# A change to a kernel

A Trainium2 kernel in Tile. Each change is traced through the code before it is run; then its result is given, and at the end why.

## The inputs

From the reference program:

~~~python
D_MODEL = 2048
BATCH = 1
SEQ = 256
DEPTH = 2
HEAD_DIM = 64
SGU_WIDTH = D_MODEL // 2
N_SGU_HEADS = SGU_WIDTH // HEAD_DIM
SGU_HEAD_DIM = SGU_WIDTH // N_SGU_HEADS
CHUNK = 128
ATTN_WIDTH = D_MODEL - SGU_WIDTH
N_Q_HEADS = ATTN_WIDTH // HEAD_DIM
N_KV_HEADS = 4
GROUP = N_Q_HEADS // N_KV_HEADS
WINDOW = 128
BLOCK = 128
NUM_BUCKETS = 32
MAX_DISTANCE = 128
IN_WIDTH = 2 * SGU_WIDTH + N_Q_HEADS * HEAD_DIM + 2 * N_KV_HEADS * HEAD_DIM
D_FF = -(-8 * D_MODEL // (3 * 256)) * 256
EPS = 1e-6
NEG_INF = -1e30
kernel_name = "hybrid_sgu_swa_sink_trunk"
_drawn_inputs = setup_inputs
def setup_inputs(seed: int = 0) -> dict:
    key = jax.random.key(seed)
    ks = jax.random.split(key, 20)
    f32 = jnp.float32
    nrm = lambda k, shape, sc: jax.random.normal(k, shape, f32) * sc
    gain = lambda k, shape: 1.0 + 0.02 * jax.random.normal(k, shape, f32)
    return {
        "x": jax.random.normal(ks[0], (BATCH, SEQ, D_MODEL), f32),
        "rel_bias": nrm(ks[1], (NUM_BUCKETS, N_Q_HEADS), 0.1),
        "norm1_g": gain(ks[2], (DEPTH, D_MODEL)),
        "w_in": nrm(ks[3], (DEPTH, D_MODEL, IN_WIDTH), D_MODEL ** -0.5),
        "sgu_norm_g": gain(ks[4], (DEPTH, N_SGU_HEADS, SGU_HEAD_DIM)),
        "sgu_w": nrm(ks[5], (DEPTH, N_SGU_HEADS, CHUNK, CHUNK), CHUNK ** -0.5),
        "sgu_b": gain(ks[6], (DEPTH, N_SGU_HEADS, CHUNK)),
        "q_norm_g": gain(ks[7], (DEPTH, HEAD_DIM)),
        "k_norm_g": gain(ks[8], (DEPTH, HEAD_DIM)),
        "sinks": nrm(ks[9], (DEPTH, N_Q_HEADS), 0.5),
        "out_norm_a": gain(ks[10], (DEPTH, SGU_WIDTH)),
        "out_norm_b": gain(ks[11], (DEPTH, ATTN_WIDTH)),
        "w_out": nrm(ks[12], (DEPTH, D_MODEL, D_MODEL), D_MODEL ** -0.5),
        "norm2_g": gain(ks[13], (DEPTH, D_MODEL)),
        "w_gate": nrm(ks[14], (DEPTH, D_MODEL, D_FF), D_MODEL ** -0.5),
        "w_up": nrm(ks[15], (DEPTH, D_MODEL, D_FF), D_MODEL ** -0.5),
        "w_down": nrm(ks[16], (DEPTH, D_FF, D_MODEL), D_FF ** -0.5),
    }
def setup_inputs(seed=0):
    import zlib
    import numpy as np
    out = dict(_drawn_inputs(seed))
    spreads = {}
    factors = {'sgu_norm_g': 7.437,
     'sgu_b': 4.959,
     'q_norm_g': 4.72,
     'k_norm_g': 4.646,
     'out_norm_a': 3.962,
     'out_norm_b': 3.755,
     'norm2_g': 3.852,
     'sinks': 5.55}
    for name, (base, spread) in spreads.items():
        noise = np.random.default_rng([zlib.crc32(name.encode()), seed]).standard_normal(out[name].shape)
        drawn = base * np.exp(spread * noise) if base else spread * noise
        out[name] = __import__('jax').numpy.asarray(drawn.astype(out[name].dtype))
    for name, factor in factors.items():
        out[name] = (out[name] * factor).astype(out[name].dtype)
    return out
~~~

## The kernel

This version passes the check below.

~~~python
import itertools
import math
from contextlib import ExitStack
import numpy as np
import concourse.bass as bass
import concourse.tile as tile
from concourse import mybir
from concourse.masks import make_identity
from concourse._compat import with_exitstack
F32 = mybir.dt.float32
F32R = mybir.dt.float32r
BF16 = mybir.dt.bfloat16
AF = mybir.ActivationFunctionType
ALU = mybir.AluOpType
AX = mybir.AxisListType
PSUM = bass.MemoryType.PSUM
P = 128
D = 2048
SEQ = 256
NTOK = SEQ // P
L = 2
HD = 64
NH = 16
NKV = 4
GRP = NH // NKV
WIN = 128
NBUCKET = 32
MAXDIST = 128
SW = 1024
DFF = 5632
NB = 512
KT = D // P
EPS = 1e-6
NEG = -1e30
NI = 3584 // NB
NFF = DFF // NB
ND = D // NB
S_BLOCKS = (1, 2, 3, 4, 5, 6, 7, 8, 9, 10)
GU_BLOCKS = tuple(b for b in range(NFF) if b not in S_BLOCKS)
CHUNK = (2, 3)
ACT_TILES = 8
HALVES = 30 * len(S_BLOCKS)
STD_UNITS = 8 * NFF + 16 * len(GU_BLOCKS)
TAIL = 16
WARM = 12
UNIT_AT = ((8, 11, 14, 17, 20, 24), (8, 11, 14, 17, 21, 25))
KV_NORM = (31, 0)
KV_T = (8, 6)
V_NORM = ((12, 2), (0, 0))
U_GATED = ((1, 1), (1, 1))
Q_PACE = (1.5, 1)
GAP = (4.5, 2.5)
Q_STEPS = 30
Q_FROM = 8
Q_UNITS = (20, 24)
Q1_AT = 6
Q_T = (((4, 6), (6, 9)), ((4, 6), (4, 7)))
SPATIAL_AT = (((8, 10), (9, 11)), ((6, 9), (7, 10)))
U_AT = (((5, 8), (2, 4)), ((3, 7), (2, 3)))
END_AT = (((22, 26), (30, 32)), ((22, 27), (31, 33)))
S_OUT = (False, True)
EXT_A_WAIT = 0.5
FF_FIRST = 5
EXT_AT = (6.5, 8, 11, 13, 16, 18, 21.5, 24)
MASK_AFTER = ((5, 5), (4, 4))
GATE_LOAD = ((24, 29), (5, 15))
PARTS = (
    "a0 a0 a1 a1 a0 a0 a1 a1 a2 a2 a2 a2 a3 a3 a3 a3 b0 b0 b1 b1 b0 b0 b1 b1 b2 b2 b2 b2 b3 b3 b3 b3",
    "a0 a0 s a0 s a0 a1 s a1 s a1 s a1 s b0 s b0 s b0 s b0 s b1 s b1 s b1 s b1 s b2 b2 b2 b2 b3 b3 b3 b3",
)
C_G1 = 0
C_G2 = C_G1 + KT
C_GA = C_G2 + KT
C_GB = C_GA + KT // 2
C_SB = C_GB + KT // 2
C_SK = C_SB + NH
C_QG = C_SK + NH
C_KG = C_QG + 1
C_L = C_KG + 1
@with_exitstack
def trunk(ctx, tc, x, xt, w_in, w_q, w_out, w_oa, w_gate, w_up, w_down, sgu_w, sgu_g, consts,
          band, out):
    nc = tc.nc
    cp = ctx.enter_context(tc.tile_pool(name="cp", bufs=1))
    wp = ctx.enter_context(tc.tile_pool(name="wp", bufs=1))
    tp = ctx.enter_context(tc.tile_pool(name="tp", bufs=8))
    zp = ctx.enter_context(tc.tile_pool(name="zp", bufs=8))
    ap = ctx.enter_context(tc.tile_pool(name="ap", bufs=2))
    sp = ctx.enter_context(tc.tile_pool(name="sp", bufs=4))
    pa = ctx.enter_context(tc.tile_pool(name="pa", bufs=5, space=PSUM))
    pd = ctx.enter_context(tc.tile_pool(name="pd", bufs=2, space=PSUM))
    pm = ctx.enter_context(tc.tile_pool(name="pm", bufs=1, space=PSUM))
    def f(t):
        return t.bitcast(F32)
    def raw_load(src, parts=1):
        raw = wp.tile([P, 2, NB], F32, tag="raw", name="raw", bufs=8)
        n = 2 // parts
        for i in range(parts):
            nc.sync.dma_start(raw[:, i * n : (i + 1) * n, :], src[:, i * n : (i + 1) * n, :])
        return raw
    def split2(raw):
        wh = wp.tile([P, 2, NB], F32R, tag="wh", name="wh", bufs=5)
        wl = wp.tile([P, 2, NB], F32R, tag="wl", name="wl", bufs=4)
        step = 2 if clock[0] > 1 else 1
        for j in range(0, 2, step):
            src = raw[:, j : j + step, :]
            nc.scalar.copy(wh[:, j : j + step, :], src)
            nc.vector.tensor_tensor(
                wl[:, j : j + step, :], src, f(wh[:, j : j + step, :]), ALU.subtract
            )
        return wh, wl
    clock = [0]
    serial = itertools.count()
    pending = []
    def later(delay, fn):
        pending.append((clock[0] + delay, next(serial), fn))
    def tick(w=1.0):
        clock[0] += w
        due = sorted((e for e in pending if e[0] <= clock[0]), key=lambda e: e[:2])
        pending[:] = [e for e in pending if e[0] > clock[0]]
        for e in due:
            e[2]()
    def new_acc(pool=pa, tag="acc"):
        return [pool.tile([P, NB], F32, tag=tag, name=f"{tag}{t}") for t in range(NTOK)]
    turns = itertools.count()
    solo = [False]
    few = [False]
    def small_ps(shape, name):
        if solo[0]:
            return pm.tile(shape, F32, tag="sm", name=name)
        homes = ((pm, "sm"), (pd, "dacc"), (pd, "dacc"), (pa, "acc"))
        pool, tag = homes[next(turns) % (3 if few[0] else 4)]
        return pool.tile(shape, F32, tag=tag, name=name)
    def mm3(acc, ah, al, wh, wl, first, last, again=False):
        nc.tensor.matmul(acc, ah, wh, start=first, stop=False, skip_group_check=again)
        nc.tensor.matmul(acc, ah, wl, start=False, stop=False, skip_group_check=again)
        nc.tensor.matmul(acc, al, wh, start=False, stop=last, skip_group_check=again)
    def unit(src, acts, acc, first, last, again=False):
        raw = raw_load(src, 2 if clock[0] < 4 else 1)
        wh, wl = split2(raw)
        for j in range(2):
            act, aj = acts[j]
            for t in range(NTOK):
                ts = slice(t * P, (t + 1) * P)
                mm3(
                    acc[t], act[:, 0, aj, ts], act[:, 1, aj, ts], wh[:, j, :], wl[:, j, :],
                    first and j == 0, last and j == 1, again,
                )
        tick()
    def product(srcs, pairs, *pool):
        acc = new_acc(*pool)
        n = len(srcs)
        for i, src in enumerate(srcs):
            unit(src, [(pairs[i], 0), (pairs[i], 1)], acc, i == 0, i == n - 1)
            yield
        return acc
    def run(steps, each=lambda: None):
        while True:
            try:
                next(steps)
            except StopIteration as e:
                return e.value
            each()
    cst = cp.tile([P, L, C_L], F32, tag="cst", name="cst")
    nc.sync.dma_start(cst, consts)
    junk = zp.tile([P, NB], BF16, tag="z", name="junk")
    nc.vector.memset(junk, 1.0)
    heat = small_ps([P, NB], "heat")
    for i in range(WARM):
        nc.tensor.matmul(heat, junk[:, :P], junk, start=i == 0, stop=i == WARM - 1)
    mhalf = cp.tile([P, 16], F32, tag="mhalf", name="mhalf")
    nc.vector.memset(mhalf, -0.5)
    tab = cp.tile([P, 16], F32, tag="tab", name="tab")
    nc.scalar.activation(tab, mhalf, AF.Gelu)
    ident = cp.tile([P, P], F32, tag="ident", name="ident")
    make_identity(nc, ident)
    def small(shape, name):
        return sp.tile(shape, F32, tag=name, name=name)
    anchor = [None]
    def inv_rms(ss, n, width):
        ms = small([P, n], f"ms{n}")
        nc.vector.tensor_scalar(ms, ss, 1.0 / width, EPS, ALU.mult, ALU.add)
        r = small([P, n], f"ir{n}")
        anchor[0] = nc.gpsimd.tensor_tensor(r, ms, mhalf[:, :n], ALU.pow)
        return r
    def split_gain(ps, lay, col, tag):
        pair = tp.tile([P, 2, 2, SEQ], F32R, tag=tag, name=tag)
        for j in range(2):
            g = cst[:, lay, col + j : col + j + 1]
            nc.scalar.activation(pair[:, 0, j, :], ps[:, j, :], AF.Copy, scale=g)
            nc.vector.scalar_tensor_tensor(
                pair[:, 1, j, :], ps[:, j, :], g, f(pair[:, 0, j, :]), ALU.mult, ALU.subtract
            )
        return pair
    def transpose_pair(blocks, ps=None):
        ps = small_ps([P, 2, SEQ], "ps_t") if ps is None else ps
        for j in range(2):
            for t in range(NTOK):
                nc.tensor.transpose(
                    ps[:, j, t * P : (t + 1) * P], blocks[t][:, j * P : (j + 1) * P], ident
                )
        return ps
    def sum_sq(dst, src):
        void = zp.tile([P, NB], BF16, tag="z", name="void")
        nc.scalar.activation(void[:, : src.free_size()], src, AF.Square, accum_out=dst)
    def finish_rms(ss, width):
        tot = small([P, NTOK], "tot")
        nc.vector.tensor_reduce(tot, ss, AX.X, ALU.add)
        r = inv_rms(tot, NTOK, width)
        return [r[:, t : t + 1] for t in range(NTOK)]
    def head_inv(zs, n, then, gap=1.5):
        sqs = []
        for z in zs:
            sq = zp.tile([P, NB], F32, tag="z", name="sq")
            nc.scalar.activation(sq[:, : n * HD], z, AF.Square)
            sqs.append(sq)
        def power():
            ss = small([P, NTOK * n], f"hs{n}")
            for t, sq in enumerate(sqs):
                nc.vector.tensor_reduce(
                    ss[:, t * n : (t + 1) * n],
                    sq[:, : n * HD].rearrange("p (h d) -> p h d", d=HD), AX.X, ALU.add,
                )
            r = inv_rms(ss, NTOK * n, HD)
            later(gap, lambda: then([r[:, t * n : (t + 1) * n] for t in range(NTOK)]))
        later(1, power)
    def bc(a, n):
        return a.unsqueeze(2).to_broadcast([P, a.shape[1], n])
    xres = cp.tile([P, NTOK, D], F32, tag="xres", name="xres")
    pairs1 = []
    ss1 = small([P, NTOK, ND], "ss4")
    def gained(ps, lay, col):
        g = zp.tile([P, 2, SEQ], F32, tag="z", name="g")
        for j in range(2):
            nc.scalar.activation(
                g[:, j, :], ps[:, j, :], AF.Copy, scale=cst[:, lay, col + j : col + j + 1]
            )
        return g
    def extend(g, pool, tag, ext, wait=1, e=None):
        q = g.rearrange("p j (t c) -> p (j t) c", t=NTOK)
        e = zp.tile([P, 4, P], F32, tag="z", name="e") if e is None else e
        nc.vector.tensor_tensor(
            e[:, 0:2, :], q[:, 0::3, :], q[:, 1:2, :].to_broadcast([P, 2, P]), ALU.subtract
        )
        nc.vector.scalar_tensor_tensor(
            e[:, 2, :], e[:, 0, :], -1.0, q[:, 3, :], ALU.mult, ALU.subtract
        )
        nc.vector.scalar_tensor_tensor(
            e[:, 3, :], e[:, 2, :], -1.0, q[:, 2, :], ALU.mult, ALU.subtract
        )
        def split():
            x = pool.tile([P, 2, 4, P], F32R, tag=tag, name="ext", bufs=8)
            nc.scalar.copy(x[:, 0], e)
            nc.vector.tensor_tensor(x[:, 1], e, f(x[:, 0]), ALU.subtract)
            ext.append(x)
        later(wait, split)
    def combine(ps, lay, col, ext):
        g = gained(ps, lay, col)
        pair = tp.tile([P, 2, 2, SEQ], F32R, tag="hT", name="hT")
        nc.scalar.copy(pair[:, 0], g)
        nc.vector.tensor_tensor(pair[:, 1], g, f(pair[:, 0]), ALU.subtract)
        extend(g, ap, "big", ext)
        return pair
    def combine_a(ps, lay, col, ext):
        ge = tp.tile([P, 2, NB], F32, tag="hT", name="ge")
        g = ge[:, 0].rearrange("p (j c) -> p j c", j=2)
        for j in range(2):
            nc.scalar.activation(
                g[:, j, :], ps[:, j, :], AF.Copy, scale=cst[:, lay, col + j : col + j + 1]
            )
        pair = tp.tile([P, 2, 2, SEQ], F32R, tag="aT", name="aT")
        nc.scalar.copy(pair[:, 0], g)
        nc.vector.tensor_tensor(pair[:, 1], g, f(pair[:, 0]), ALU.subtract)
        extend(g, tp, "hT", ext, EXT_A_WAIT, ge[:, 1].rearrange("p (n c) -> p n c", n=4))
        return pair
    def seven(src, pairs, ext, out, end=lambda sg: None, soon=False, by_dma=(), put_off=False):
        bank = [pa.tile([P, NB], F32, tag="acc", name=f"m{i}") for i in range(5)]
        def s_unit(raw, m, i, op, first, last):
            wh, wl = split2(raw)
            for j in range(2):
                ah, al = (op(2 * i + j, h) for h in range(2))
                mm3(
                    bank[m], ah, al, wh[:, j, :], wl[:, j, :], first and j == 0,
                    last and j == 1, m in (0, 2),
                )
            tick(0.5)
        def a_op(k, t):
            return lambda p, h: pairs[p][:, h, k, t * P : (t + 1) * P]
        def e_op(n):
            return lambda p, h: ext[p][:, h, n, :]
        kept = []
        before = []
        for i in range(4):
            b11 = raw_load(src(0, 0, i))
            b12 = raw_load(src(0, 1, i))
            b22 = raw_load(src(1, 1, i))
            t2 = ap.tile([P, 2, NB], F32, tag="spt", name="t2", bufs=4)
            first, last = i == 0, i == 3
            s_unit(b11, 0, i, a_op(0, 0), first, last)
            yield
            if soon and first:
                s_unit(b22, 4, i, e_op(3), first, last)
                yield
            nc.vector.tensor_tensor(b11, b11, b12, ALU.add)
            nc.vector.tensor_tensor(t2, b11, b22, ALU.add)
            if i in by_dma:
                nc.gpsimd.dma_start(b12, src(1, 1, i), accum_op=ALU.add)
            s_unit(b11, 1, i, e_op(1), first, last)
            yield
            if i not in by_dma:
                nc.vector.tensor_tensor(b12, b12, b22, ALU.add)
            s_unit(t2, 3, i, e_op(2), first, last)
            anchor[0] = nc.gpsimd.dma_start(t2, src(1, 0, i), accum_op=ALU.add)
            yield
            if before:
                s_unit(*before.pop())
                yield
            if not (soon and first):
                s_unit(b22, 4, i, e_op(3), first, last)
                yield
            kept.append(t2)
            if put_off and i in by_dma and not last:
                before.append((b12, 2, i, e_op(0), first, last))
                continue
            s_unit(b12, 2, i, e_op(0), first, last)
            yield
        m0, c12, c21, c22 = (
            zp.tile([P, NB], F32, tag="z", name=v) for v in ("m0", "c12", "c21", "c22")
        )
        nc.scalar.copy(m0, bank[0])
        nc.vector.tensor_tensor(m0, bank[3], m0, ALU.add)
        yield
        def add(out, x, y):
            nc.vector.tensor_tensor(out, x, y, ALU.add)
        steps = {
            0: lambda: add(c21, bank[2], m0),
            1: lambda: (nc.scalar.copy(bank[2], c21), add(c12, bank[1], m0)),
            2: lambda: (add(c22, bank[1], c21), add(c12, bank[4], c12)),
            5: lambda: out(0, bank[0], m0, c12),
        }
        for i in range(8):
            if i < 4:
                s_unit(raw_load(src(1, 0, i)), 0, i, a_op(1, 0), False, i == 3)
            else:
                s_unit(kept[i - 4], 2, i - 4, a_op(1, 1), False, i == 7)
            yield
            steps.get(i, lambda: None)()
        later(1, lambda: out(1, bank[2], c21, c22))
        end([m0, c21])
        yield
    def seven_low(src, pairs, ext, out):
        def half(raw, acc, op, i, first=False, stop=False):
            wh, wl = split2(raw)
            for j in range(2):
                ah, al = (op(2 * i + j, h) for h in range(2))
                mm3(
                    acc, ah, al, wh[:, j, :], wl[:, j, :], first and i + j == 0,
                    stop and i + j == 2, not first,
                )
            tick(0.5)
        def a_op(k, t):
            return lambda p, h: pairs[p][:, h, k, t * P : (t + 1) * P]
        def e_op(n):
            return lambda p, h: ext[p][:, h, n, :]
        def bank(name):
            return pa.tile([P, NB], F32, tag="acc", name=name)
        def held(name):
            return tp.tile([P, 2, NB], F32, tag="hT", name=name)
        x, y, s = [], [], []
        acc0 = bank("l0")
        for i in range(2):
            x.append(raw_load(src(0, 0, i)))
            y.append(held("ys"))
            nc.sync.dma_start(y[i], src(0, 1, i))
            b22 = raw_load(src(1, 1, i))
            s.append(held("ss"))
            half(x[i], acc0, a_op(0, 0), i, True, True)
            yield
            nc.vector.tensor_tensor(x[i], x[i], y[i], ALU.add)
            nc.vector.tensor_tensor(s[i], x[i], b22, ALU.add)
            anchor[0] = nc.gpsimd.dma_start(y[i], src(1, 1, i), accum_op=ALU.add)
        acc1 = bank("l1")
        nc.scalar.copy(acc1, acc0)
        for i in range(2):
            half(s[i], acc1, e_op(2), i, False, True)
            anchor[0] = nc.gpsimd.dma_start(s[i], src(1, 0, i), accum_op=ALU.add)
            yield
        mp = wp.tile([P, 2, NB], F32, tag="raw", name="mp", bufs=8)
        nc.scalar.copy(mp[:, 0], acc1)
        acc2 = bank("l2")
        for i in range(2):
            half(y[i], acc2, e_op(0), i, True, True)
            yield
        nc.scalar.copy(mp[:, 1], acc2)
        for i in range(2):
            half(raw_load(src(1, 0, i)), acc0, a_op(1, 0), i, False, True)
            yield
        out(0, 0, acc0, 1)
        for i in range(2):
            half(x[i], acc1, e_op(1), i, False, True)
            yield
        nc.vector.tensor_tensor(mp[:, 1], acc1, mp[:, 1], ALU.add)
        for i in range(2):
            half(s[i], acc2, a_op(1, 1), i, False, True)
            yield
            if i == 0:
                out(1, 1, mp[:, 1], -1)
        nc.vector.tensor_tensor(mp[:, 0], acc2, mp[:, 0], ALU.add)
        for i in range(2):
            half(raw_load(src(1, 1, i)), acc1, e_op(3), i, False, True)
            yield
            if i == 0:
                out(0, 1, mp[:, 0], 1)
        out(1, 0, acc1, -1)
    def q_product(lay, pairs, ext):
        q = {"k": 0}
        q["steps"] = seven(
            lambda r, c, i: w_q[lay, c, i, r], pairs, ext, lambda *a: q["out"](*a),
            soon=True, by_dma=range(4 if lay == 0 else 0),
        )
        return q
    def q_to(q, share):
        while q["k"] < min(share, 1) * Q_STEPS:
            solo[0] = True
            next(q["steps"])
            q["k"] += 1
            solo[0] = q["k"] < Q_STEPS
    ext1 = []
    xrs = [None]
    def first_pair(p, pairs=pairs1, ext=ext1):
        if p % 2 == 0:
            xrs[0] = ap.tile([P, 4, SEQ], F32, tag="big", name="xr", bufs=8)
        xr = xrs[0][:, 2 * (p % 2) : 2 * (p % 2) + 2, :]
        nc.sync.dma_start(xr, xt[:, 2 * p : 2 * p + 2, :])
        pairs.append(split_gain(xr, 0, C_G1 + 2 * p, "hT"))
        at = EXT_AT[p] - clock[0]
        later(at, lambda: extend(gained(xr, 0, C_G1 + 2 * p), tp, "aT", ext, 2))
    def load_x(t, h, ss=ss1):
        c = slice(h * D // 2, (h + 1) * D // 2)
        nc.sync.dma_start(xres[:, t, c], x[t * P : (t + 1) * P, c])
        for n in range(2 * h, 2 * h + 2):
            sum_sq(ss[:, t, n : n + 1], xres[:, t, n * NB : (n + 1) * NB])
    for p in range(2):
        first_pair(p)
    for p in range(2, KT // 2):
        later(p - 1, lambda p=p: first_pair(p))
    for i in range(2 * NTOK):
        later(7 + 2.5 * i, lambda i=i: load_x(i // 2, i % 2))
    now_q = q_product(0, pairs1, ext1)
    for lay in range(L):
        layer = {}
        def begin(lay=lay, layer=layer, ss1=ss1):
            layer["rstd1"] = finish_rms(ss1, D)
            nsink = small([P, NH], "nsink")
            nc.vector.tensor_scalar(nsink, cst[:, lay, C_SK : C_SK + NH], -1.0, None, ALU.mult)
            layer["nsink"] = nsink
            nr = small([P, NTOK], "nr")
            layer["nrstd1"] = [nr[:, t : t + 1] for t in range(NTOK)]
            def negate():
                for t in range(NTOK):
                    nc.vector.tensor_scalar(
                        layer["nrstd1"][t], layer["rstd1"][t], -1.0, None, ALU.mult
                    )
            later(4, negate)
        zkv = []
        kT = zp.tile([P, 2, SEQ], F32, tag="z", name="kT")
        def kv_norm(acc, lay=lay, layer=layer, zkv=zkv, kT=kT):
            kd = []
            zz = ap.tile([P, NTOK, NB], F32, tag="big", name="zkv", bufs=8)
            for t in range(NTOK):
                zkv.append(zz[:, t])
                if lay > 0:
                    nc.scalar.activation(zz[:, t], acc[t], AF.Copy, scale=layer["rstd1"][t])
                else:
                    nc.scalar.copy(zz[:, t], acc[t])
            def scaled(inv):
                for t in range(NTOK):
                    k = zp.tile([P, NKV, HD], F32, tag="z", name="k")
                    kin = zkv[t][:, : NKV * HD].rearrange("p (h d) -> p h d", d=HD)
                    nc.vector.tensor_tensor(k, kin, bc(inv[t], HD), ALU.mult)
                    kd.append(k.rearrange("p h d -> p (h d)"))
            def to_T():
                ps = transpose_pair(kd)
                nc.scalar.activation(kT, ps, AF.Copy, scale=cst[:, lay, C_KG : C_KG + 1])
            def norm():
                if lay == 0:
                    for t in range(NTOK):
                        nc.scalar.mul(zkv[t], zkv[t], layer["rstd1"][t])
                head_inv([z[:, : NKV * HD] for z in zkv], NKV, scaled, GAP[lay])
                later(KV_T[lay], to_T)
            later(KV_NORM[lay], norm)
        qT = [
            ap.tile([P, 4, SEQ], F32, tag="big", name=f"qT{b}", bufs=8) for b in range(2)
        ]
        qz = ([], [])
        def q_out(t, psum, z, c, layer=layer, qz=qz):
            nc.scalar.activation(z, psum, AF.Copy, scale=layer["rstd1"][t])
            qz[0].append(z)
            qz[1].append(c)
        def q_norm(b, lay=lay, layer=layer, qT=qT, qz=qz):
            qn = qz[b]
            if b == 1:
                for t in range(NTOK):
                    nc.scalar.mul(qn[t], qn[t], layer["nrstd1"][t])
            def scaled(inv):
                for t in range(NTOK):
                    z3 = qn[t].rearrange("p (h d) -> p h d", d=HD)
                    nc.vector.tensor_tensor(z3, z3, bc(inv[t], HD), ALU.mult)
            head_inv(qn, 8, scaled)
            def to_T(c):
                ps = transpose_pair([qn[t][:, 2 * c * P : (2 * c + 2) * P] for t in range(NTOK)])
                nc.scalar.activation(
                    qT[b][:, 2 * c : 2 * c + 2, :], ps, AF.Copy,
                    scale=cst[:, lay, C_QG : C_QG + 1],
                )
            for c in range(2):
                later(Q_T[lay][b][c], lambda c=c: to_T(c))
        ssb = small([P, NTOK, 2], "ssb")
        ob = {}
        bias = {}
        pairs_b = [None] * NKV
        def load_bias(g, bias=bias):
            bt = ap.tile([P, GRP, SEQ], F32, tag="big", name="bias", bufs=8)
            nc.gpsimd.dma_start(bt, band[g])
            bias[g] = bt
        def attend(gp, t, i0, n, zkv=zkv, kT=kT, qT=qT, ob=ob, bias=bias, layer=layer):
            nk = (t + 1) * P
            nh = 2 * n
            isl = slice(i0, i0 + n)
            nsink = layer["nsink"].rearrange("p (g i) -> p g i", i=GRP)[:, 2 * gp : 2 * gp + 2, isl]
            s = ap.tile([P, 2, n, nk], F32, tag="spt", name="s", bufs=4)
            ps = [small_ps([P, n, nk], f"ps_s{r}") for r in range(2)]
            for i in range(n):
                for r in range(2):
                    rows = slice(HD * r, HD * r + HD)
                    nc.tensor.matmul(
                        ps[r][:, i, :], qT[gp][rows, i0 + i, t * P : (t + 1) * P], kT[rows, gp, :nk],
                        start=True, stop=True,
                    )
            for r in range(2):
                nc.vector.scalar_tensor_tensor(
                    s[:, r], ps[r], 1.0 / math.sqrt(HD), bias[2 * gp + r][:, isl, SEQ - nk :],
                    ALU.mult, ALU.add,
                )
            def row(name):
                return small([P, 2 * GRP], name)[:, :nh].rearrange("p (r i) -> p r i", r=2)
            m, nm, es, den, rden = (row(v) for v in ("m", "nm", "es", "den", "rden"))
            nc.vector.tensor_reduce(m, s, AX.X, ALU.max)
            nc.vector.scalar_tensor_tensor(nm, m, -1.0, nsink, ALU.mult, ALU.min)
            nc.vector.tensor_tensor(es, nm, nsink, ALU.subtract)
            def exps():
                for r in range(2):
                    for i in range(n):
                        nc.scalar.activation(
                            s[:, r, i], s[:, r, i], AF.Exp, bias=nm[:, r, i : i + 1],
                            accum_out=den[:, r, i : i + 1],
                        )
                nc.scalar.activation(es, es, AF.Exp)
            s8 = s.rearrange("p r i (b k) -> p (r i b) k", k=P)
            pts = []
            def turn():
                pt = ap.tile([P, 8, P], F32, tag="spt", name="pt", bufs=4)
                pts.append(pt)
                for half in range(2):
                    pst = small_ps([P, 4, P], "ps_p")
                    for i in range(4):
                        nc.tensor.transpose(pst[:, i, :], s8[:, 4 * half + i, :], ident)
                    nc.scalar.copy(pt[:, 4 * half : 4 * half + 4], pst)
            def weigh():
                pt = pts[0]
                nc.vector.tensor_tensor(rden, den, es, ALU.add)
                nc.vector.reciprocal(rden, rden)
                pv = small_ps([P, 2, n, HD], "ps_v")
                for r in range(2):
                    cols = slice((NKV + 2 * gp + r) * HD, (NKV + 2 * gp + r + 1) * HD)
                    for i in range(n):
                        for b in range(t + 1):
                            nc.tensor.matmul(
                                pv[:, r, i], pt[:, (r * n + i) * (t + 1) + b, :], zkv[b][:, cols],
                                start=b == 0, stop=b == t,
                            )
                if (gp, t) not in ob:
                    ob[gp, t] = zp.tile([P, NB], F32, tag="z", name="ob")
                o4 = ob[gp, t].rearrange("p (r i d) -> p r i d", r=2, d=HD)[:, :, isl]
                nc.vector.tensor_tensor(
                    o4, pv, rden.unsqueeze(3).to_broadcast([P, 2, n, HD]), ALU.mult
                )
            later(1, exps)
            later(2.95, turn)
            later(5, weigh)
        def attend_end(gp, r, lay=lay, ob=ob, ssb=ssb, pairs_b=pairs_b):
            if r == 0:
                for t in range(NTOK):
                    sum_sq(ssb[:, t, gp : gp + 1], ob[gp, t])
            g = 2 * gp + r
            ps = transpose_pair([ob[gp, t][:, r * 2 * P : (r + 1) * 2 * P] for t in range(NTOK)])
            pairs_b[g] = split_gain(ps, lay, C_GB + 2 * g, "aT")
        gate = {}
        wms = {}
        def gate_load(b, lay=lay, wms=wms):
            wm = ap.tile([P, 8, P], F32, tag="big", name="wm", bufs=8)
            with tc.issue_after(anchor[0].ins):
                nc.gpsimd.dma_start(wm, sgu_w[lay, :, 8 * b : 8 * b + 8, :])
            wms[b] = wm
            def mask():
                with tc.issue_after(anchor[0].ins):
                    nc.gpsimd.affine_select(
                        out=wm, in_=wm, pattern=[[0, 8], [1, P]], compare_op=ALU.is_ge, fill=0.0,
                        base=0, channel_multiplier=-1,
                    )
            later(MASK_AFTER[lay][b], mask)
        def v_gate(b, acc, lay=lay, layer=layer, gate=gate, wms=wms):
            gb = zp.tile([P, NB], F32, tag="z", name="gb")
            nc.scalar.dma_start(gb, sgu_g[lay, b * NB : (b + 1) * NB].partition_broadcast(P))
            v = ap.tile([P, NTOK, NB], F32, tag="big", name="v", bufs=8)
            vh = v.rearrange("p c (h d) -> p h c d", d=HD)
            gate[b] = v
            def spatial(half):
                hs = slice(4 * half, 4 * half + 4)
                ps = small_ps([P, 4, NTOK, HD], "ps_g")
                for h in range(4):
                    nc.tensor.matmul(
                        ps[:, h], wms[b][:, 4 * half + h, :], vh[:, 4 * half + h],
                        start=True, stop=True,
                    )
                sb = cst[:, lay, C_SB + 8 * b + 4 * half : C_SB + 8 * b + 4 * half + 4]
                for t in range(NTOK):
                    nc.vector.tensor_tensor(vh[:, hs, t], ps[:, :, t], bc(sb, HD), ALU.add)
            for t in range(NTOK):
                nc.scalar.activation(v[:, t], acc[t], AF.Gelu, scale=layer["rstd1"][t])
            def scaled(inv):
                for t in range(NTOK):
                    v3 = v[:, t].rearrange("p (h d) -> p h d", d=HD)
                    nc.vector.tensor_tensor(v3, v3, bc(inv[t], HD), ALU.mult)
                    nc.vector.tensor_tensor(v[:, t], v[:, t], gb, ALU.mult)
            def norm():
                head_inv([v[:, t] for t in range(NTOK)], 8, scaled, GAP[lay])
                for half in range(2):
                    later(SPATIAL_AT[lay][b][half], lambda half=half: spatial(half))
            if V_NORM[lay][b]:
                later(V_NORM[lay][b], norm)
            else:
                norm()
        ssa = small([P, NTOK, 2], "ssa")
        pairs_a = []
        ext_a = []
        def u_gated(b, acc, lay=lay, layer=layer, gate=gate, ssa=ssa, pairs_a=pairs_a, ext_a=ext_a):
            us = []
            for t in range(NTOK):
                u = zp.tile([P, NB], F32, tag="z", name="u")
                nc.scalar.activation(u, acc[t], AF.Gelu, scale=layer["rstd1"][t])
                us.append(u)
            def gated():
                for t, u in enumerate(us):
                    nc.vector.tensor_tensor(u, u, gate[b][:, t], ALU.mult)
            def squares():
                for t, u in enumerate(us):
                    sum_sq(ssa[:, t, b : b + 1], u)
            later(U_GATED[lay][b], gated)
            later(U_GATED[lay][b] + 1, squares)
            def to_T(c):
                ps = transpose_pair([us[t][:, 2 * c * P : (2 * c + 2) * P] for t in range(NTOK)])
                if S_OUT[lay]:
                    pairs_a.append(combine_a(ps, lay, C_GA + 4 * b + 2 * c, ext_a))
                else:
                    pairs_a.append(split_gain(ps, lay, C_GA + 4 * b + 2 * c, "aT"))
            for c in range(2):
                later(U_AT[lay][b][c], lambda c=c: to_T(c))
        def norm_block(n, ss, pairs, lay, col, ext=None):
            def to_T(c):
                lo = n * NB + 2 * c * P
                ps = pm.tile([P, 2, SEQ], F32, tag="sm", name="ps_n")
                transpose_pair([xres[:, t, lo : lo + 2 * P] for t in range(NTOK)], ps)
                at = col + 4 * n + 2 * c
                pairs.append(
                    split_gain(ps, lay, at, "hT") if ext is None else combine(ps, lay, at, ext)
                )
            for c in range(2):
                later(2 + c, lambda c=c: to_T(c))
            for t in range(NTOK):
                sum_sq(ss[:, t, n : n + 1], xres[:, t, n * NB : (n + 1) * NB])
        def block(nb, *pool, lay=lay, pairs=pairs1):
            return product([w_in[lay, nb, c] for c in range(KT // 2)], pairs, *pool)
        now_q["out"] = q_out
        count = [ND * 2 if lay > 0 else -Q_FROM]
        def with_q(q=now_q, count=count, lay=lay):
            count[0] += 1
            if count[0] > 0:
                q_to(q, (count[0] / Q_UNITS[lay]) ** Q_PACE[lay])
        later(1 if lay > 0 else 18, begin)
        beside = (pd, "dacc")
        kv_norm(run(block(4, *(beside if lay > 0 else ())), with_q))
        later(GATE_LOAD[lay][0], lambda gate_load=gate_load: gate_load(0))
        later(GATE_LOAD[lay][1], lambda gate_load=gate_load: gate_load(1))
        v_gate(0, run(block(2, *beside), with_q))
        if lay == 0:
            v_gate(1, run(block(3, *beside), with_q))
        if lay == 0:
            acc_u = product([w_in[lay, 0, c] for c in range(KT // 2)], pairs1, *beside)
            for _ in range(Q_UNITS[0] - 16):
                next(acc_u)
                with_q()
        later(1, lambda q_norm=q_norm: q_norm(0))
        later(Q1_AT, lambda q_norm=q_norm: q_norm(1))
        for g in range(2):
            load_bias(g)
        units = [(gp, t, i0, n) for gp in range(2) for t, i0, n in ((0, 0, GRP), (1, 0, 2), (1, 2, 2))]
        for i, (gp, t, i0, n) in enumerate(units):
            at = UNIT_AT[lay][i]
            later(at, lambda gp=gp, t=t, i0=i0, n=n, attend=attend: attend(gp, t, i0, n))
            if i == 2:
                for g in range(2, NKV):
                    later(at, lambda g=g, load_bias=load_bias: load_bias(g))
        for gp in range(2):
            for r in range(2):
                later(END_AT[lay][gp][r], lambda gp=gp, r=r, attend_end=attend_end: attend_end(gp, r))
        rstds = {}
        def finish_mixed(kind, ss, lay=lay, rstds=rstds):
            rstds[kind] = finish_rms(ss, SW)
            if kind == "a" and S_OUT[lay]:
                na = small([P, NTOK], "na")
                def negate():
                    for t in range(NTOK):
                        nc.vector.tensor_scalar(
                            na[:, t : t + 1], rstds["a"][t], -1.0, None, ALU.mult
                        )
                later(3, negate)
                rstds["na"] = [na[:, t : t + 1] for t in range(NTOK)]
        later(END_AT[lay][1][0] + 1, lambda ssb=ssb, finish_mixed=finish_mixed: finish_mixed("b", ssb))
        if lay > 0:
            v_gate(1, run(block(3)))
        for b in range(2):
            u_gated(b, run(acc_u if lay == 0 and b == 0 else block(b)))
        later(3, lambda ssa=ssa, finish_mixed=finish_mixed: finish_mixed("a", ssa))
        ss2 = small([P, NTOK, ND], "ss4")
        pairs2 = []
        ext2 = []
        def part(kind, n, rstds=rstds):
            pairs, base = (pairs_b, NKV) if kind == "b" else (pairs_a, 0)
            acc = new_acc()
            for c in range(NKV):
                unit(w_out[lay, n, base + c], [(pairs[c], 0), (pairs[c], 1)], acc, c == 0, c == NKV - 1)
                yield
            for t in range(NTOK):
                xs = xres[:, t, n * NB : (n + 1) * NB]
                nc.vector.scalar_tensor_tensor(
                    xs, acc[t], rstds[kind][t], xs, ALU.mult, ALU.add
                )
        def residual(n, t, c, sign, rstds=rstds):
            xs = xres[:, t, n * NB : (n + 1) * NB]
            r = rstds["a"][t] if sign > 0 else rstds["na"][t]
            nc.vector.scalar_tensor_tensor(xs, c, r, xs, ALU.mult, ALU.add)
        parts = {}
        whole = {}
        def complete(n, whole=whole, ss2=ss2, pairs2=pairs2, ext2=ext2, norm_block=norm_block):
            whole[n] = whole.get(n, 0) + 1
            if whole[n] == 2:
                norm_block(n, ss2, pairs2, lay, C_G2, ext2)
        low = seven_low(
            lambda r, c, i: w_oa[lay, c, i, r], pairs_a, ext_a,
            lambda c, t, acc, sign: residual(2 + c, t, acc, sign),
        )
        n_low = 0
        for name in PARTS[lay].split():
            if name == "s":
                few[0] = True
                next(low)
                n_low += 1
                continue
            kind, n = name[0], int(name[1])
            if name not in parts:
                parts[name] = [part(kind, n), 0]
            if n_low == 14:
                next(low, None)
                few[0] = False
                n_low += 1
                for m in range(2, ND):
                    complete(m)
            next(parts[name][0])
            parts[name][1] += 1
            if parts[name][1] == NKV:
                next(parts[name][0], None)
                complete(n)
        rstd2 = finish_rms(ss2, D)
        nr = small([P, NTOK], "nr")
        nrstd2 = [nr[:, t : t + 1] for t in range(NTOK)]
        def negate(rstd2=rstd2, nrstd2=nrstd2):
            for t in range(NTOK):
                nc.vector.tensor_scalar(nrstd2[t], rstd2[t], -1.0, None, ALU.mult)
        later(2, negate)
        ss1 = small([P, NTOK, ND], "ss4")
        pairs1 = []
        ext1 = []
        final_out = lay == L - 1
        pairs_f = {}
        def act_T(b, c, sg, pairs_f=pairs_f):
            ps = pm.tile([P, 2, SEQ], F32, tag="sm", name="ps_f")
            transpose_pair([sg[t][:, 2 * c * P : (2 * c + 2) * P] for t in range(NTOK)], ps)
            pair = tp.tile([P, 2, 2, SEQ], F32R, tag="aT", name="aT")
            nc.scalar.copy(pair[:, 0], ps)
            nc.vector.tensor_tensor(pair[:, 1], ps, f(pair[:, 0]), ALU.subtract)
            pairs_f.setdefault(b, []).append(pair)
        held = []
        live = [0]
        def release(live=live, held=held, act_T=act_T):
            while held and live[0] < ACT_TILES:
                live[0] += 1
                act_T(*held.pop(0))
        def act_later(b, sg, held=held, release=release):
            for c in range(2):
                def ready(c=c):
                    held.append((b, c, sg))
                    release()
                later(2 + c, ready)
        def gated(t, psum, sg, c, rstd2=rstd2, nrstd2=nrstd2):
            nc.scalar.activation(sg, psum, AF.Silu, scale=rstd2[t])
            nc.vector.scalar_tensor_tensor(sg, c, nrstd2[t], sg, ALU.mult, ALU.mult)
        def s_block(b, lay=lay, pairs2=pairs2, ext2=ext2, gated=gated, act_later=act_later):
            return seven(
                lambda r, c, i: (w_gate, w_up)[c][lay, b, i, r], pairs2, ext2, gated,
                lambda sg: act_later(b, sg), soon=b == S_BLOCKS[0], by_dma=(0, 2), put_off=True,
            )
        seven_done = [False]
        def s_stream(s_block=s_block):
            for b in S_BLOCKS:
                yield from s_block(b)
        seeds = []
        left = [NFF]
        def even(b, w, lay=lay, pairs2=pairs2):
            acc = new_acc(pd, "dacc")
            for i in range(4):
                for q in range(2):
                    acts = [(pairs2[2 * i + j], q) for j in range(2)]
                    unit(w[lay, b, i, q], acts, acc, i == 0 and q == 0, i == 3 and q == 1)
                    yield True
            return acc
        def gate_up(b, even=even, act_later=act_later, seeds=seeds, left=left):
            acc = yield from even(b, w_gate)
            sg = []
            for t in range(NTOK):
                s = zp.tile([P, NB], F32, tag="z", name="sg")
                nc.scalar.activation(s, acc[t], AF.Silu, scale=rstd2[t])
                sg.append(s)
            acc = yield from even(b, w_up)
            for t in range(NTOK):
                nc.vector.scalar_tensor_tensor(
                    sg[t], acc[t], rstd2[t], sg[t], ALU.mult, ALU.mult
                )
                later(1.5 + 0.5 * t, lambda t=t: left[0] < NFF or seeds[0](0, t))
            act_later(b, sg)
        accs = {}
        full = {}
        def seed(n, t, accs=accs, final_out=final_out, seven_done=seven_done):
            if (n, t) not in accs:
                on_pa = seven_done[0] and (final_out or n == 1)
                pool, tag = (pa, "acc") if on_pa else (pd, "dacc")
                accs[n, t] = pool.tile([P, NB], F32, tag=tag, name=f"{tag}{t}")
                nc.scalar.copy(accs[n, t], xres[:, t, n * NB : (n + 1) * NB])
        seeds.append(seed)
        def flush(t, full=full):
            if t in full:
                full.pop(t)()
        def turn_over(t, token, nxt, full=full, flush=flush, seed=seed):
            if full.get(t) is token:
                flush(t)
                if nxt is not None:
                    seed(nxt, t)
        def down(blocks, lay=lay, pairs_f=pairs_f, norm_block=norm_block, ss1=ss1, pairs1=pairs1, ext1=ext1, left=left, live=live, release=release, accs=accs, full=full, seed=seed, flush=flush, turn_over=turn_over):
            left[0] -= len(blocks)
            final = left[0] == 0
            last = final and lay == L - 1
            def out_of(n, t, acc):
                parts = 2 if last and n == ND - 1 and t == NTOK - 1 else 1
                w = NB // parts
                for i in range(parts):
                    cs = slice(n * NB + i * w, n * NB + (i + 1) * w)
                    xs = xres[:, t, cs]
                    by_vector = i == 1 and t == 1
                    (nc.vector.tensor_copy if by_vector else nc.scalar.copy)(
                        xs, acc[:, i * w : (i + 1) * w]
                    )
                    if last:
                        queue = nc.scalar if parts > 1 and t == 1 and i == 0 else nc.sync
                        queue.dma_start(out[t * P : (t + 1) * P, cs], xs)
                if t == NTOK - 1 and final and lay < L - 1:
                    norm_block(n, ss1, pairs1, lay + 1, C_G1, ext1)
            for n in range(ND):
                for t in range(NTOK):
                    if seven_done[0] and (last or n == 1):
                        seed(n, t)
                        flush(t)
                    else:
                        flush(t)
                        seed(n, t)
                if seven_done[0] and n < (ND - 1 if last else 2):
                    for t in range(NTOK):
                        seed(n + 1, t)
                acc = [accs.pop((n, t)) for t in range(NTOK)]
                for k, b in enumerate(blocks):
                    for c in range(2):
                        pair = pairs_f[b][c]
                        unit(
                            w_down[lay, b, n, c], [(pair, 0), (pair, 1)], acc,
                            False, k == len(blocks) - 1 and c == 1, True,
                        )
                        if n == ND - 1:
                            live[0] -= 1
                            release()
                        yield True
                end = final and n == ND - 1
                for t in range(NTOK):
                    token = lambda n=n, t=t, acc=acc: out_of(n, t, acc[t])
                    full[t] = token
                    if end:
                        flush(t)
                    else:
                        nxt = (n + 1) % ND
                        later(1 + 0.5 * t, lambda t=t, token=token, nxt=nxt: turn_over(t, token, nxt))
        def std_stream(gate_up=gate_up, down=down, pairs_f=pairs_f, left=left):
            gus = list(GU_BLOCKS)
            downed = set()
            while left[0]:
                full = [b for b in sorted(pairs_f) if len(pairs_f[b]) == 2 and b not in downed]
                rest = left[0] == len(full)
                if len(full) >= (CHUNK[0] if downed else 1) or rest:
                    blocks = full[: CHUNK[1]]
                    downed.update(blocks)
                    yield from down(blocks)
                elif gus:
                    yield from gate_up(gus.pop(0))
                else:
                    yield False
        other = std_stream()
        done = 0
        while done < FF_FIRST and next(other):
            done += 1
        for k, _ in enumerate(s_stream()):
            while done < FF_FIRST + (k + 1) * (STD_UNITS - TAIL - FF_FIRST) / HALVES and next(other, False):
                done += 1
        seven_done[0] = True
        if lay < L - 1:
            now_q = q_product(lay + 1, pairs1, ext1)
        done = -2 * ND
        for went in other:
            if not went:
                tick()
                continue
            done += 1
            if lay < L - 1 and done > 0:
                q_to(now_q, done / Q_UNITS[1])
def _bucket(dist):
    n = np.maximum(dist, 0)
    exact = NBUCKET // 2
    nf = np.maximum(n, 1).astype(np.float32)
    large = exact + (
        np.log(nf / np.float32(exact)) / np.float32(math.log(MAXDIST / exact))
        * np.float32(NBUCKET - exact)
    ).astype(np.int32)
    return np.where(n < exact, n, np.minimum(large, NBUCKET - 1))
def _blocks(w):
    l, k, n = w.shape
    return np.ascontiguousarray(
        w.reshape(l, k // (2 * P), 2, P, n // NB, NB).transpose(0, 4, 1, 3, 2, 5)
    )
def _parities(w):
    l, k, n = w.shape
    return w.reshape(l, k // (4 * P), 2, 2, P, n // NB, NB).transpose(0, 5, 1, 3, 4, 2, 6)
def _cols(g):
    return g.reshape(-1, P).T
def kernel(**inputs):
    import concourse.bacc as bacc
    from concourse.bass_utils import run_bass_kernel_spmd
    a = {k: np.asarray(v) for k, v in inputs.items()}
    x = a["x"].reshape(SEQ, D)
    xt = x.T.reshape(KT, P, SEQ).transpose(1, 0, 2)
    consts = np.concatenate(
        [
            np.concatenate(
                [
                    _cols(a["norm1_g"][l]),
                    _cols(a["norm2_g"][l]),
                    _cols(a["out_norm_a"][l]),
                    _cols(a["out_norm_b"][l]),
                    a["sgu_b"][l].T,
                    np.broadcast_to(a["sinks"][l], (P, NH)),
                    np.concatenate([a["q_norm_g"][l]] * 2)[:, None],
                    np.concatenate([a["k_norm_g"][l]] * 2)[:, None],
                ],
                axis=1,
            )[:, None]
            for l in range(L)
        ],
        axis=1,
    )
    dist = np.arange(P)[:, None] + P - np.arange(SEQ)[None]
    valid = (dist >= 0) & (dist < WIN)
    band = np.where(valid[..., None], a["rel_bias"][_bucket(dist)], np.float32(NEG))
    band = band.transpose(2, 0, 1).reshape(NKV, GRP, P, SEQ).transpose(0, 2, 1, 3)
    q0, q1 = 2 * SW, 2 * SW + NH * HD
    wq = a["w_in"][:, :, q0:q1].reshape(L, D, 2, 2, GRP, HD).transpose(0, 1, 2, 4, 3, 5)
    w_in = np.concatenate([a["w_in"][:, :, :q0], a["w_in"][:, :, q1:]], axis=2)
    down = a["w_down"].reshape(L, NFF, 2, 2, P, ND, NB).transpose(0, 1, 5, 2, 4, 3, 6)
    arrays = {
        "x": x,
        "xt": xt,
        "w_in": _blocks(w_in),
        "w_q": _parities(wq.reshape(L, D, NH * HD)),
        "w_out": _blocks(a["w_out"]),
        "w_oa": _parities(a["w_out"][:, :SW, 2 * NB :]),
        "w_gate": _parities(a["w_gate"]),
        "w_up": _parities(a["w_up"]),
        "w_down": down,
        "sgu_w": a["sgu_w"].transpose(0, 3, 1, 2),
        "sgu_g": a["sgu_norm_g"].reshape(L, SW),
        "consts": consts,
        "band": band,
    }
    arrays = {f"in_{k}_dram": np.ascontiguousarray(v) for k, v in arrays.items()}
    nc = bacc.Bacc("TRN2", target_bir_lowering=False, num_devices=1, dynamic_dma_scratch_size=4096)
    args = [
        nc.dram_tensor(k, v.shape, mybir.dt.from_np(v.dtype), kind="ExternalInput").ap()
        for k, v in arrays.items()
    ]
    args.append(nc.dram_tensor("out_0_dram", (SEQ, D), F32, kind="ExternalOutput").ap())
    with tile.TileContext(nc) as tc:
        trunk(tc, *args)
    r = run_bass_kernel_spmd(nc, [arrays], core_ids=[0])
    return r.results[0]["out_0_dram"].reshape(1, SEQ, D)
~~~

## The check

Each version is built for the chip and then run in the instruction-level simulator with its race detector on. The run must end, and the outputs must be finite and agree with the reference within bounds. A version can fail by a data race, a semaphore race, a deadlock, NaN or inf, wrong values, a read of memory that it has not written, or a refusal by the build. The simulator fills memory that was never written with NaN and refuses most reads of bytes that still belong to an earlier tile. Tile gives a tile its slot at its first write; tiles of one tag take their slots in the order in which the code first writes them, while other ready work may be reordered; a deadlock over slots is found when the kernel is built.

## Change 1, to the kernel above

~~~diff
--- before.py
+++ after.py
@@ -43,7 +43,7 @@
 STD_UNITS = 8 * NFF + 16 * len(GU_BLOCKS)
 TAIL = 16
 WARM = 12
-UNIT_AT = ((8, 11, 14, 17, 20, 24), (8, 11, 14, 17, 21, 25))
+UNIT_AT = ((7.5, 10, 12.5, 15, 18, 20.5), (8, 11, 14, 17, 21, 25))
 KV_NORM = (31, 0)
 KV_T = (8, 6)
 V_NORM = ((12, 2), (0, 0))
@@ -57,15 +57,15 @@
 Q_T = (((4, 6), (6, 9)), ((4, 6), (4, 7)))
 SPATIAL_AT = (((8, 10), (9, 11)), ((6, 9), (7, 10)))
 U_AT = (((5, 8), (2, 4)), ((3, 7), (2, 3)))
-END_AT = (((22, 26), (30, 32)), ((22, 27), (31, 33)))
-S_OUT = (False, True)
+END_AT = (((21, 24), (26.5, 28.5)), ((22, 27), (31, 33)))
+S_OUT = (True, True)
 EXT_A_WAIT = 0.5
 FF_FIRST = 5
 EXT_AT = (6.5, 8, 11, 13, 16, 18, 21.5, 24)
 MASK_AFTER = ((5, 5), (4, 4))
 GATE_LOAD = ((24, 29), (5, 15))
 PARTS = (
-    "a0 a0 a1 a1 a0 a0 a1 a1 a2 a2 a2 a2 a3 a3 a3 a3 b0 b0 b1 b1 b0 b0 b1 b1 b2 b2 b2 b2 b3 b3 b3 b3",
+    "a0 a0 s a0 a1 s a0 a1 s s a1 s s a1 s s b0 s b0 s b0 s b0 s s s b1 b1 b1 b1 b2 b2 b2 b2 b3 b3 b3 b3",
     "a0 a0 s a0 s a0 a1 s a1 s a1 s a1 s b0 s b0 s b0 s b0 s b1 s b1 s b1 s b1 s b2 b2 b2 b2 b3 b3 b3 b3",
 )
 C_G1 = 0
~~~

### Trace

1. The diff, hunk by hunk.
   - `UNIT_AT[0]` becomes (7.5, 10, 12.5, 15, 18, 20.5): the clock offsets of layer 0's six `attend` calls, which touch `qT`, `kT`, `zkv`, tag "spt" and small PSUM tiles.
   - `END_AT[0]` becomes ((21, 24), (26.5, 28.5)): `attend_end`, tag "aT", `ssb`, and `finish_mixed("b")`.
   - `S_OUT[0]` becomes True: layer 0 uses `combine_a`, `ext_a` and `na`, with tags "hT" and "aT".
   - `PARTS[0]` drops a2 and a3 and gains "s": `seven_low`, pa tag "acc", `w_oa[0]`.

2. Counts in `PARTS[0]`. The "s" entries number 1, 2, 4, 6, 8 ahead of b0, then 9, 10, 11 and 14. `seven_low` yields two per loop over seven loops, also 14. a0, a1 and b0 to b3 appear four times each. Columns 2 and 3 come from `residual(2 + c, ...)`, and `complete(m)` supplies their first count. The counts agree.

3. PSUM banks. a0 holds two "acc" tiles, `l0` one and a1 two, which makes 5 of 5. `l1` is first written at the third "s", after a0's fourth unit and its residual add. `l2` comes at the fifth "s" and takes a0's other bank. b0 starts after a1 ends. `few` keeps small tiles out of pa. This closes.

4. Tag "hT", 8 slots. `pairs1` holds all eight until block(1) reads each for the last time. Four `ge`, four ext, two `ys` and two `ss` follow. Live at once at the end: 4 ext + 2 `ys` + 2 `ss` = 8, each `ge` being freed by its split. No cycle shows here.

5. Clock in layer 0. Let T be the clock when the `UNIT_AT` entries are queued. `count` runs from -8 through 24 units of blocks 4, 2 and 3 and 4 units of `acc_u` to 20, so `q_to` has run all 30 steps by T and adds no later half ticks. Remaining ticks: four of `acc_u` (T+1 to T+4), eight of block(1) (T+5 to T+12), then the parts: a0 13, a0 14, s 14.5, a0 15.5, a1 16.5, s 17, a0 18, a1 19, s 19.5, s 20, a1 21, s 21.5, s 22, a1 23, s 23.5, s 24, b0 25, s 25.5, b0 26.5, s 27, b0 28, s 28.5.

6. Are `pairs_a` and `ext_a` ready? `to_T` falls at T+9, T+12, T+14 and T+16 (fired at 16.5). The second "s" starts at 16.5 and reads `pairs_a[3]`. `ext_a[3]` is due at 17 and fires in that "s" tick, before the fourth "s" needs it. This closes.

7. Are `pairs_b` ready? b0 units start at 24, 25.5, 27 and 28.5, while `attend_end` fires at 21, 24, 26.5 and 28.5. The last `weigh` of gp 1 is due at 26 and sorts ahead of the 26.5 entry in the same tick. This closes.

8. Is `qT` written before each `attend`? For gp 0, `q_norm(0)` runs at T+1 and its `to_T` at T+5 and T+7; the first `attend` is due at T+7.5. Sound. For gp 1, `later(Q1_AT, ...)` runs `q_norm(1)` at exactly T+6. `Q_T[0][1]` is (6, 9), so `to_T(0)` is due at T+12 and `to_T(1)` at T+15. `UNIT_AT[0][3]`, now 15 and formerly 17, puts `attend(1, 0, 0, 4)` at T+15 too.

9. The tie. T is a multiple of 0.5, so both times are equal exactly. No tick lands on 15; both entries come due at 15.5. `due` is sorted by `key=lambda e: e[:2]`, that is time, then serial. The `attend` entry took its serial at T, and `to_T(1)` took its own at T+6, so `attend` runs first.

10. What it reads. With i0 = 0 and n = `GRP` = 4, `qT[gp][rows, i0 + i, t * P : (t + 1) * P]` covers `qT[1][:, 0:4, 0:128]`. Only `qT[b][:, 2 * c : 2 * c + 2, :]` with c = 0 has been written. Rows 2 and 3 belong to `to_T(1)`, emitted afterwards. Tile orders accesses by the order written, so the later write waits for this read and cannot feed it. "big" has 8 slots; four `xr`, `zkv`, two `wm`, two `v` and `qT[0]` also use the tag, so the bytes were last another tile's.

11. Weighing. Steps 2 to 7 close. Step 9 is fixed by the tracing order and holds on every schedule: matmuls i = 2 and 3 of layer 0's `attend(1, 0, 0, 4)` should read a part of `qT[1]` that this tile has not written. The expected first failure is a refused read of unwritten or earlier-tile bytes.

Verdict before the run: it reads memory that it has not written, or goes out of bounds (chance of passing: 4 in 100).

### Result

The version read memory that it had not written, or went out of bounds.

~~~text
RuntimeError: Attempt to read data for sbuf tensor qT1_125 (id: 18) accessed memory that's potentially conflicting with
  - wm_943 (line 601, id: 191)
~~~

## Trying a fix

Steps 8 to 10 found this: `qT1_125` is the `qT[1]` whose later half the fourth `attend` reads before `to_T(1)` is traced, and `wm_943`, allocated at line 601, likely held that "big" slot. The new 15 in `UNIT_AT[0]` must sort after `to_T(1)`.

~~~diff
--- before.py
+++ after.py
@@ -44,5 +44,5 @@
 TAIL = 16
 WARM = 12
-UNIT_AT = ((7.5, 10, 12.5, 15, 18, 20.5), (8, 11, 14, 17, 21, 25))
+UNIT_AT = ((7.5, 10, 12.5, 15.5, 18, 20.5), (8, 11, 14, 17, 21, 25))
 KV_NORM = (31, 0)
 KV_T = (8, 6)
~~~

Both entries still fire in the tick at T+15.5, but 15 sorts before 15.5, so the whole `qT[1]` is written first. The later `exps`, `turn` and `weigh` keep their times. "spt" stays within four tiles and "hT" peaks at eight, because `ss` is first written after the yield. The remaining risk is a slot cycle or a value fault in layer 0's newly enabled `seven_low`. Chance of passing: 85 in 100.

The patched version passed the check.

The run confirms that the refused read is gone and that layer 0's `seven_low` passes the check; the patched version was not run on a chip. The patch cures the fault and gives up nothing traced: `attend` still fires at the 15.5 tick. With 15 kept, a second offset in `Q_T[0][1]` of 8.5 would by the code also put `to_T(1)` first, though no run tested it.

## Why change 1 failed

The rule that decides it is in the code: `due` sorts by time and then serial, so at equal times the entry queued earlier runs first. Dependencies follow written order, so the later `to_T(1)` cannot feed the earlier read. Before the change `attend` was due at 17, two ticks after `to_T(1)`. A chip would be harmed too, by the code: half of the q columns of that `attend` call would be leftover data (not run).

The trace in hindsight. The forecast was right; step 9 decided it with the equal due time and the serial order, and step 10 followed it to the unwritten half of `qT[1]`. Recounted: 14 "s" entries; ticks 14.5 then 15.5; `to_T` at 12 and 15; `attend_end` firing at 21, 24, 26.5 and 28.5. The patched version keeps `S_OUT`, `PARTS` and `END_AT`, so the doubts closed in steps 3, 4, 6 and 7 are settled for the check. No second fault showed.

To carry over. When a change moves the times of deferred callbacks, compare each consumer's due time with that of every producer of the bytes it reads, and where they are equal apply the queue's tie-break: here the entry queued earlier runs first.
